# A change to a kernel

A Trainium2 kernel in Tile for eight cores. Each change is traced through the code before it is run; then its result is given, and at the end why.

## The inputs

From the reference program:

~~~python
D_MODEL = 1024
BATCH = 1
SEQ = 1024
DEPTH = 1
GRID_W = 64
CTX_LEN = 256
HEAD_DIM = 64
ATTN_HEADS = 8
ATTN_KV_HEADS = 2
GQA_GROUP = ATTN_HEADS // ATTN_KV_HEADS
RET_HEADS = 8
ATTN_WIDTH = ATTN_HEADS * HEAD_DIM
KV_WIDTH = ATTN_KV_HEADS * HEAD_DIM
RET_WIDTH = RET_HEADS * HEAD_DIM
MIX_WIDTH = ATTN_WIDTH + RET_WIDTH
IN_PROJ_WIDTH = ATTN_WIDTH + 2 * KV_WIDTH + 4 * RET_WIDTH
SPLITS = (ATTN_WIDTH, ATTN_WIDTH + KV_WIDTH, ATTN_WIDTH + 2 * KV_WIDTH,
          ATTN_WIDTH + 2 * KV_WIDTH + RET_WIDTH, ATTN_WIDTH + 2 * KV_WIDTH + 2 * RET_WIDTH,
          ATTN_WIDTH + 2 * KV_WIDTH + 3 * RET_WIDTH)
FFN_HIDDEN = -(-8 * D_MODEL // (3 * 256)) * 256
N_MOD = 6
QBLOCK = 128
RET_CHUNK = 128
ROPE_BASE = 10000.0
ATTN_SCALE = HEAD_DIM ** -0.5
EPS = 1e-6
kernel_name = 'hybrid_gqa_retention_dit_block'
_drawn_inputs = setup_float32
def setup_float32(seed: int = 0) -> dict:
    key = jax.random.key(0)
    ks = jax.random.split(key, 18)
    D = D_MODEL
    nrm = lambda k, shape: jax.random.normal(k, shape, jnp.float32)
    w = lambda k, shape, fan_in, g=1.0: nrm(k, shape) * (g * fan_in ** -0.5)
    gain = lambda k, shape: 1.0 + 0.05 * nrm(k, shape)
    gammas = 1.0 - 2.0 ** (-5.0 - jnp.arange(RET_HEADS, dtype=jnp.float32))
    base = jnp.log(-jnp.log(gammas))
    return {
        'x': nrm(ks[0], (BATCH, SEQ, D)),
        'c': nrm(ks[1], (BATCH, D)),
        'ctx': nrm(ks[2], (BATCH, CTX_LEN, D)),
        'c_ctx': nrm(ks[3], (D,)),
        'w_mod': w(ks[4], (DEPTH, D, N_MOD * D), D, 0.5),
        'b_mod': 0.02 * nrm(ks[5], (DEPTH, N_MOD * D)),
        'g_pre_mix': gain(ks[6], (DEPTH, D)),
        'g_post_mix': gain(ks[7], (DEPTH, D)),
        'g_pre_ffn': gain(ks[8], (DEPTH, D)),
        'g_post_ffn': gain(ks[9], (DEPTH, D)),
        'w_in': w(ks[10], (DEPTH, D, IN_PROJ_WIDTH), D),
        'q_norm_g': gain(ks[11], (DEPTH, HEAD_DIM)),
        'k_norm_g': gain(ks[12], (DEPTH, HEAD_DIM)),
        'ret_decay_fwd': base + 0.1 * nrm(ks[13], (DEPTH, RET_HEADS)),
        'ret_decay_bwd': base + 0.1 * nrm(ks[14], (DEPTH, RET_HEADS)),
        'w_out': w(ks[15], (DEPTH, MIX_WIDTH, D), MIX_WIDTH),
        'w_ffn_in': w(ks[16], (DEPTH, D, 2 * FFN_HIDDEN), D),
        'w_ffn_out': w(ks[17], (DEPTH, FFN_HIDDEN, D), FFN_HIDDEN),
    }
def setup_float32(seed=0):
    import zlib
    import numpy as np
    out = dict(_drawn_inputs(seed))
    spreads = {}
    factors = {'g_post_mix': 3.746,
     'g_pre_ffn': 2.991,
     'g_post_ffn': 3.8,
     'q_norm_g': 8.0,
     'k_norm_g': 8.0}
    for name, (base, spread) in spreads.items():
        noise = np.random.default_rng([zlib.crc32(name.encode()), seed]).standard_normal(out[name].shape)
        drawn = base * np.exp(spread * noise) if base else spread * noise
        out[name] = __import__('jax').numpy.asarray(drawn.astype(out[name].dtype))
    for name, factor in factors.items():
        out[name] = (out[name] * factor).astype(out[name].dtype)
    return out
def setup_inputs():
    return {k: jnp.asarray(v).astype(jnp.bfloat16) for k, v in setup_float32(0).items()}
~~~

## The kernel

This version passes the check below.

~~~python
import numpy as np
import concourse.bass as bass
from concourse import mybir
BF = mybir.dt.bfloat16
H16 = mybir.dt.float16
F32 = mybir.dt.float32
ACT = mybir.ActivationFunctionType
OP = mybir.AluOpType
AX = mybir.AxisListType
ET = mybir.EngineType
EPS = 1e-6
D = 1024
HID = 2816
ALL = [list(range(8))]
DEPTH = 3
WBUFS = 17
def input_shard_spec():
    eight = ("core_a", "core_b", "hbm")
    return {
        "x": (None, eight, None),
        "c": (None, eight),
        "c_ctx": (eight,),
        "w_mod": (None, eight, None),
    }
def _tables():
    import ml_dtypes
    n_freq = 16
    inv = 10000.0 ** (-np.arange(n_freq, dtype=np.float64) / n_freq)
    pos = np.arange(1024)
    ang = np.concatenate([(pos // 64)[:, None] * inv, (pos % 64)[:, None] * inv], axis=1)
    c, s = np.cos(ang), np.sin(ang)
    rope = np.concatenate([c, c, -s, s], axis=1).astype(np.float32)
    p = np.arange(128, dtype=np.float32)
    j, i = np.meshgrid(p, p, indexing="ij")
    posrow = np.concatenate([np.tile(p + 1, (64, 1)), np.tile(128 - p, (64, 1))], axis=0)
    posc = -np.stack([127 - p, p, 255 - p, 127 - p, p, 128 + p, p, p], axis=1)
    tab = np.concatenate([np.eye(128), np.maximum(i - j, 0), np.maximum(j - i, 0), posrow, posc], axis=1)
    return rope, tab.astype(ml_dtypes.bfloat16)
def kernel(tc, ins, outs):
    nc = tc.nc
    V, S, G, T = nc.vector, nc.scalar, nc.gpsimd, nc.tensor
    out = outs[0]
    rope_np, tab_np = _tables()
    rope_d = nc.inline_tensor(rope_np, name="rope_tab")
    tab_d = nc.inline_tensor(tab_np, name="const_tab")
    with (
        tc.sbuf_pool(name="cst", bufs=1) as cp,
        tc.sbuf_pool(name="wts", bufs=WBUFS) as wp,
        tc.sbuf_pool(name="wrk", bufs=2) as kp,
        tc.psum_pool(name="ps", bufs=8) as pp,
    ):
        n = [0]
        def sb(shape, dt, name, tag=None):
            return cp.tile(shape, dt, name=name, tag=tag or name)
        def tmp(shape, dt, tag, bufs=2):
            n[0] += 1
            return kp.tile(shape, dt, name=f"{tag}_{n[0]}", tag=tag, bufs=bufs)
        def psB(shape=(128, 512), dt=F32, hint="psB"):
            n[0] += 1
            return pp.tile(list(shape), dt, name=f"{hint}{n[0]}", tag="B", bufs=8)
        modr = sb([128, 8, 32], F32, "modr")
        modr2 = sb([128, 8, 32], F32, "modr2")
        KX = sb([65, 8, 256], H16, "KX")
        VX = sb([128, 8, 130], BF, "VX")
        KVr = sb([128, 8, 64], BF, "KVr")
        STr = sb([128, 8, 64], BF, "STr")
        OUTr = [sb([128, 8, 256], BF, f"OUTr{i}") for i in range(4)]
        with (
            tc.collective(
                replica_groups=ALL,
                shared_outs=[modr[:], modr2[:], KX[0:64], VX[:], KVr[:], STr[:]] + [o[:] for o in OUTr],
                sems=10,
            ) as cc,
            tc.manual_schedule(engines={ET.PE, ET.Activation, ET.DVE, ET.Pool, ET.SP}),
        ):
            sems = list(cc.sems)
            def bcast(dst, src, repeat=None, rearrange=None):
                s = sems.pop(0)
                kw = dict(repeat=repeat) if repeat else dict(rearrange=rearrange)
                inc = cc.remote_dma_broadcast_einops(dst, src, remote_sem=s, **kw)
                cc.wait_inc(s, inc, acquire=[dst])
            issued = []
            def dep(d, on, why):
                tc.add_manual_dep(d.ins, on.ins.name, mybir.DependencyInfo(mybir.DependencyClass.Sync, mybir.DependencyReason.DATA), reason=why)
            def wload(dst, src, after=None):
                d = nc.sync.dma_start(out=dst, in_=src)
                if len(issued) >= DEPTH:
                    dep(d, issued[-DEPTH], "pace the weight stream")
                if after is not None:
                    dep(d, after, "behind an exchange")
                issued.append(d)
            def wtile():
                n[0] += 1
                return wp.tile([128, 2048], BF, name=f"w{n[0]}", tag="w")
            def wpiece(src, after=None):
                t = wtile()
                wload(t[:].rearrange("p (k n) -> p k n", k=src.shape[1]) if len(src.shape) == 3 else t[:], src, after)
                return t
            def wblock(src, c0, after=None):
                return [wpiece(src[:, 4 * h:4 * h + 4, c0:c0 + 512], after if h == 0 else None) for h in range(2)]
            wmod = ins["w_mod"][0]
            win = ins["w_in"][0].rearrange("(k p) n -> p k n", p=128)
            wo = ins["w_out"][0].rearrange("(k p) n -> p k n", p=128)
            ccol = sb([128, 2], BF, "ccol")
            nc.sync.dma_start(out=ccol[:, 0:1], in_=ins["c"][:, :].rearrange("o p -> p o"))
            S.dma_start(out=ccol[:, 1:2], in_=ins["c_ctx"][:].unsqueeze(1))
            wm1 = wpiece(wmod[:, 0:2048])
            xt = sb([128, D], BF, "xt")
            nc.sync.dma_start(out=xt[:], in_=ins["x"][0])
            vecs = sb([80, 128], BF, "vecs")
            nc.sync.dma_start(out=vecs[0:48, :], in_=ins["b_mod"][0].rearrange("(r q) -> r q", q=128))
            for i, g in enumerate(("g_pre_mix", "g_post_mix", "g_pre_ffn", "g_post_ffn")):
                nc.sync.dma_start(out=vecs[48 + 8 * i:56 + 8 * i, :], in_=ins[g][0].rearrange("(r q) -> r q", q=128))
            S.preload_act_table_set("natural_log_exp_and_others")
            tab = sb([128, 520], BF, "tab")
            S.dma_start(out=tab[:], in_=tab_d[:, :])
            dec = sb([128, 18], BF, "dec")
            S.dma_start(out=dec[:, 0:8], in_=ins["ret_decay_fwd"][0].partition_broadcast(128))
            S.dma_start(out=dec[:, 8:16], in_=ins["ret_decay_bwd"][0].partition_broadcast(128))
            gqk = sb([128, 128], BF, "gqk")
            pid = nc.gpsimd.partition_id()
            ropet = sb([128, 128], F32, "ropet")
            G.dma_start(out=ropet[:], in_=rope_d[bass.ds(pid * 128, 128), :])
            G.dma_start(out=dec[:, 16:17], in_=ins["ret_decay_fwd"][0, bass.ds(pid, 1)].partition_broadcast(128))
            G.dma_start(out=dec[:, 17:18], in_=ins["ret_decay_bwd"][0, bass.ds(pid, 1)].partition_broadcast(128))
            KC = sb([65, 2, 256], H16, "KC")
            vpay = sb([128, 2, 65], BF, "vpay")
            VC = sb([128, 2, 2, 65], BF, "VC")
            V.memset(KX[64:65], 1.0)
            V.memset(KC[64:65], 1.0)
            V.memset(vpay[:, :, 64:65], 1.0)
            V.memset(VC[:, :, :, 64:65], 1.0)
            epst = sb([128, 1], F32, "epst")
            V.memset(epst[:], EPS)
            onet = sb([128, 1], F32, "onet")
            V.memset(onet[:], 1.0)
            ln8 = sb([128, 1], F32, "ln8")
            V.memset(ln8[:], float(np.log(0.125)))
            ident = tab[:, 0:128]
            identh = sb([128, 128], H16, "identh")
            def warm(ps, count):
                w = ps.shape[-1] if len(ps.shape) == 2 else None
                for _ in range(count):
                    T.matmul(ps[:, 0:512], ident, tab[:, 0:512], start=True, stop=True, skip_group_check=True)
            def rstd(ss, width):
                r = tmp([128, width], F32, f"rstd{width}", bufs=4)
                m = tmp([128, width], F32, f"ms{width}", bufs=4)
                S.activation(m[:], ss, ACT.Ln, bias=epst[:])
                S.activation(r[:], m[:], ACT.Exp, scale=-0.5)
                return r
            def sumsq(src, s):
                junk = tmp([128, D], BF, "junk", bufs=1)
                S.activation(junk[:, 0:src.shape[-1]], src, ACT.Square, scale=1.0 / 32, accum_out=s)
            csil = sb([128, 2], BF, "csil")
            ce = sb([128, 2], F32, "ce")
            S.activation(ce[:], ccol[:], ACT.Exp, scale=-1.0)
            V.tensor_scalar(ce[:], ce[:], 1.0, None, OP.add)
            V.reciprocal(ce[:], ce[:])
            V.tensor_tensor(csil[:], ce[:], ccol[:], OP.mult)
            V.tensor_copy(identh[:], ident)
            psm = psB([128, 16, 2])
            for b in range(16):
                T.matmul(psm[:, b, :], wm1[:, b * 128:(b + 1) * 128], csil[:], start=(b == 0), stop=True, skip_group_check=True)
            mod1 = sb([128, 32], F32, "mod1")
            gate = V.tensor_copy(mod1[:], psm[:].rearrange("p a b -> p (a b)"))
            bcast(modr[:], mod1[:], repeat="R p f -> S p R f")
            w_kv = [wtile()]
            for hf in range(2):
                wload(w_kv[0][:, 1024 * hf:1024 * hf + 1024].rearrange("p (k n) -> p k n", k=4), win[:, 4 * hf:4 * hf + 4, 512:768], gate)
            nc.sync.dma_start(out=gqk[:, 64:128], in_=ins["k_norm_g"][0].partition_broadcast(128))
            nc.sync.dma_start(out=gqk[:, 0:64], in_=ins["q_norm_g"][0].partition_broadcast(128))
            w_qa = wblock(win, 0)
            ct = sb([128, 2, D], BF, "ct", tag="s4a")
            wload(ct[:], ins["ctx"][0].rearrange("(t p) d -> p t d", p=128))
            def xhat(src):
                s = tmp([128, 1], F32, "ss", bufs=4)
                sumsq(src, s[:])
                r = rstd(s[:], 1)
                xh = tmp([128, D], H16, "xh", bufs=3)
                V.tensor_scalar(xh[:], src, r[:], None, OP.mult)
                return xh
            def transposes(xh):
                pt = psB([128, 8, 128], H16)
                for k in range(8):
                    T.transpose(pt[:, k, :], xh[:, k * 128:(k + 1) * 128], identh[:])
                return pt
            chT = sb([128, 8, 2, 128], H16, "chT")
            xh = xhat(xt[:])
            vT = sb([128, 80], F32, "vT")
            ptv = psB([128, 80], BF)
            T.transpose(ptv[:], vecs[0:80, :], tab[0:80, 0:80])
            S.activation(vT[:], ptv[:], ACT.Copy)
            ptx = [psB([128, 4, 128], H16) for _ in range(2)]
            for k in range(8):
                T.transpose(ptx[k // 4][:, k % 4, :], xh[:, k * 128:(k + 1) * 128], identh[:])
            m1 = sb([128, 2, 8, 2], F32, "m1")
            V.tensor_reduce(m1[:].rearrange("p a k v -> p (a k v)"), modr[:].rearrange("p r f -> p f r"), AX.X, OP.add)
            V.tensor_tensor(m1[:].rearrange("p a k v -> p (a k) v"), m1[:].rearrange("p a k v -> p (a k) v"),
                            vT[:, 0:16].unsqueeze(2).to_broadcast([128, 16, 2]), OP.add)
            Am = sb([128, 8, 2], F32, "Am")
            V.scalar_tensor_tensor(Am[:], m1[:, 1], 1.0, vT[:, 48:56].unsqueeze(2).to_broadcast([128, 8, 2]), OP.add, OP.mult)
            hT = sb([128, 8, 128], H16, "hT", tag="s2b")
            hcT = sb([128, 8, 256], H16, "hcT", tag="s4c")
            for k in range(8):
                if k < 4:
                    V.tensor_scalar(hT[:, k, :], ptx[0][:, k, :], Am[:, k, 0:1], m1[:, 0, k, 0:1], OP.mult, OP.add)
                else:
                    S.activation(hT[:, k, :], ptx[1][:, k - 4, :], ACT.Identity, scale=Am[:, k, 0:1], bias=m1[:, 0, k, 0:1])
            lg = sb([128, 18], F32, "lg")
            S.activation(lg[:, 0:16], dec[:, 0:16], ACT.Exp)
            lgcol = sb([128, 8], F32, "lgcol")
            A1 = sb([128, 8, 128], F32, "A1", tag="s4b")
            A2 = sb([128, 8, 128], F32, "A2", tag="s4a")
            D1 = sb([128, 8, 128], F32, "D1", tag="hid")
            b3 = lambda ap, m: ap.unsqueeze(m).to_broadcast([128, 8, 128])
            G.tensor_copy(lgcol[0:64, :], lg[0:64, 0:8])
            G.tensor_copy(lgcol[64:128, :], lg[64:128, 8:16])
            G.tensor_tensor(A1[:], b3(tab[:, 128:256], 1), b3(lg[:, 0:8], 2), OP.mult)
            Cq, Sq, Ck, Sk = (sb([128, 64], H16, f"rt{i}") for i in range(4))
            def rope_tab(Ct, St, o):
                V.tensor_tensor(Ct[:], ropet[:, 0:64], gqk[:, o:o + 64], OP.mult)
                V.tensor_tensor(St[:, 0:32], ropet[:, 64:96], gqk[:, o + 32:o + 64], OP.mult)
                V.tensor_tensor(St[:, 32:64], ropet[:, 96:128], gqk[:, o:o + 32], OP.mult)
            crs = []
            def ctx_stat(t):
                s = tmp([128, 1], F32, "ss", bufs=4)
                sumsq(ct[:, t, :], s[:])
                crs.append(rstd(s[:], 1))
            def ctx_hat(t):
                xh = tmp([128, D], H16, "xh", bufs=3)
                V.tensor_scalar(xh[:], ct[:, t, :], crs[t][:], None, OP.mult)
                ch.append(xh)
            ch = []
            rope_tab(Ck, Sk, 64)
            V.tensor_scalar(gqk[:, 0:64], gqk[:, 0:64], 0.125, None, OP.mult)
            rope_tab(Cq, Sq, 0)
            gkh = sb([128, 64], H16, "gkh")
            G.tensor_copy(gkh[:], gqk[:, 64:128])
            posc = sb([128, 8], F32, "posc")
            G.tensor_copy(posc[:], tab[:, 512:520])
            ropeb = sb([128, 2, 128], BF, "ropeb")
            G.tensor_copy(ropeb[:, 0, :], ropet[:])
            G.tensor_scalar(ropeb[:, 1, :], ropet[:], 0.125, None, OP.mult)
            def proj(w, ncol, lhs=None, pre=0):
                ps = psB([128, 512], hint="proj")
                warm(ps, pre)
                for k in range(8):
                    if len(w) == 2:
                        r = w[k // 4][:, (k % 4) * 512:(k % 4) * 512 + 512]
                    else:
                        r = w[0][:, k * 256:(k + 1) * 256]
                    T.matmul(ps[:, 0:ncol], hT[:, k, :] if lhs is None else lhs(k), r, start=(k == 0), stop=(k == 7))
                return ps
            def heads(ap):
                return ap.rearrange("p (h e) -> p h e", e=64)
            def squares(ps, H):
                sq = tmp([128, H, 64], F32, f"sq{H}", bufs=1 if H > 2 else 3)
                S.activation(sq[:], ps, ACT.Square, scale=0.125)
                return sq
            def head_ss(sq, H):
                ss = tmp([128, H], F32, f"ssh{H}", bufs=4)
                V.tensor_reduce(ss[:], sq[:], AX.X, OP.add)
                return ss
            def rope(dst, src, Ct, St, H, dt, tag, E=V):
                t1 = tmp([128, H, 64], dt, f"{tag}1", bufs=1)
                t2 = tmp([128, H, 64], dt, f"{tag}2", bufs=1)
                E.tensor_tensor(t1[:], src, Ct.unsqueeze(1).to_broadcast([128, H, 64]), OP.mult)
                for h in range(2):
                    E.tensor_tensor(t2[:, :, 32 * h:32 * h + 32], src[:, :, 32 - 32 * h:64 - 32 * h],
                                    St[:, 32 * h:32 * h + 32].unsqueeze(1).to_broadcast([128, H, 32]), OP.mult)
                E.tensor_tensor(dst, t1[:], t2[:], OP.add)
            pk = proj(w_kv, 256, pre=3)
            sq = squares(heads(pk[:, 0:128]), 2)
            kraw = tmp([128, 2, 64], H16, "kraw")
            S.activation(kraw[:], heads(pk[:, 0:128]), ACT.Copy)
            ss = head_ss(sq, 2)
            r = rstd(ss[:], 2)
            g_v = V.tensor_copy(vpay[:, :, 0:64], heads(pk[:, 128:256]))
            krope = tmp([128, 2, 64], H16, "krope")
            rope(krope[:], kraw[:], Ck[:], Sk[:], 2, H16, "rk")
            kn = tmp([128, 2, 64], H16, "kn")
            g_k = V.tensor_tensor(kn[:], krope[:], r[:].unsqueeze(2).to_broadcast([128, 2, 64]), OP.mult)
            pq = proj(w_qa, 512)
            sqq = squares(heads(pq[:]), 8)
            qraw = tmp([128, 8, 64], H16, "qraw", bufs=1)
            S.activation(qraw[:], heads(pq[:]), ACT.Copy)
            pt = psB([64, 2, 128], H16)
            for h in range(2):
                T.transpose(pt[:, h, :], kn[:, h, :], identh[:])
            kpay = sb([64, 256], H16, "kpay")
            V.tensor_copy(kpay[:], pt[:].rearrange("p a b -> p (a b)"))
            bcast(KX[0:64], kpay[:], repeat="R p f -> S p R f")
            bcast(VX[:], vpay[:].rearrange("p a b -> p (a b)"), repeat="R p f -> S p R f")
            w_kr = wblock(win, 1280)
            w_vr = wblock(win, 1792, g_k)
            w_own = sb([128, 8, 128], BF, "w_own")
            G.dma_start(out=w_own[:, :, 0:64], in_=win[:, :, bass.ds(pid * 64 + 1280, 64)])
            G.dma_start(out=w_own[:, :, 64:128], in_=win[:, :, bass.ds(pid * 64 + 1792, 64)])
            G.tensor_tensor(A2[:], b3(tab[:, 256:384], 1), b3(lg[:, 8:16], 2), OP.mult)
            G.tensor_tensor(A1[:], A1[:], A2[:], OP.add)
            G.tensor_tensor(D1[:], b3(tab[:, 384:512], 1), b3(lgcol[:], 2), OP.mult)
            w_gr = wblock(win, 2304)
            w_qr = wblock(win, 768)
            wm2 = [wpiece(wmod[:, 2048 * (1 + i):2048 * (2 + i)]) for i in range(2)]
            w_o = [wblock(wo, 512 * b) for b in range(2)]
            ssq = head_ss(sqq, 8)
            rq = rstd(ssq[:], 8)
            for t in range(2):
                ctx_stat(t)
            qrope = tmp([128, 8, 64], H16, "qrope", bufs=1)
            rope(qrope[:], qraw[:], Cq[:], Sq[:], 8, H16, "rq")
            qn = tmp([128, 8, 64], H16, "qn", bufs=1)
            V.tensor_tensor(qn[:], qrope[:], rq[:].unsqueeze(2).to_broadcast([128, 8, 64]), OP.mult)
            def context_h(ks, E):
                for k in ks:
                    src = chT[:, k].rearrange("p t q -> p (t q)")
                    if E is S:
                        S.activation(hcT[:, k, :], src, ACT.Identity, scale=Am[:, k, 1:2], bias=m1[:, 0, k, 1:2])
                    else:
                        E.tensor_scalar(hcT[:, k, :], src, Am[:, k, 1:2], m1[:, 0, k, 1:2], OP.mult, OP.add)
            dcT = sb([128, 8, 128], BF, "dcT")
            mask = sb([128, 8, 128], BF, "mask")
            def spin(count):
                warm(psB(hint="wm"), count)
            krr = sb([128, 8, 64], BF, "krr")
            kd = sb([128, 8, 2, 64], BF, "kd", tag="s2c")
            wk = sb([128, 8, 2], F32, "wk")
            vr = sb([128, 8, 64], BF, "vr")
            krw = tmp([128, 8, 64], BF, "krw", bufs=1)
            def ret_k():
                pkr = proj(w_kr, 512)
                S.activation(krw[:], heads(pkr[:]), ACT.Copy)
                rope(krr[:], krw[:], ropeb[:, 1, 0:64], ropeb[:, 1, 64:128], 8, BF, "rr", E=G)
                for d in range(2):
                    S.activation(wk[:, :, d], lg[:, 8 * d:8 * d + 8], ACT.Exp, scale=posc[:, d:d + 1])
                for d in range(2):
                    G.tensor_tensor(kd[:, :, d, :], krr[:], wk[:, :, d:d + 1].to_broadcast([128, 8, 64]), OP.mult)
            vrw = tmp([128, 8, 64], BF, "vrw", bufs=1)
            vsum = tmp([128, 8], F32, "vsum", bufs=1)
            QT = sb([65, 8, 128], H16, "QT")
            for hf in range(2):
                pt = psB([64, 4, 128], H16)
                for h in range(4):
                    T.transpose(pt[:, h, :], qn[:, 4 * hf + h, :], identh[:])
                if hf == 0:
                    V.tensor_copy(QT[0:64, 0:4], pt[:])
                else:
                    S.activation(QT[0:64, 4:8], pt[:], ACT.Copy)
            for t in range(2):
                ctx_hat(t)
            def ctx_T(t):
                ptc = transposes(ch[t])
                S.activation(chT[:, :, t, :], ptc[:], ACT.Copy)
            E1 = tmp([128, 8, 128], BF, "xh", bufs=3)
            def masks():
                S.activation(E1[:], A1[:], ACT.Exp, scale=-1.0)
                S.activation(dcT[:], D1[:], ACT.Exp, scale=-1.0)
                G.tensor_tensor(mask[:], E1[:], ident.unsqueeze(1).to_broadcast([128, 8, 128]), OP.add)
            def ret_v():
                pvr = proj(w_vr, 512)
                S.activation(vrw[:], heads(pvr[:]), ACT.Copy)
            def ret_vc():
                V.tensor_reduce(vsum[:], vrw[:], AX.X, OP.add)
                V.tensor_scalar(vsum[:], vsum[:], 1.0 / 64, None, OP.mult)
                G.tensor_tensor(vr[:], vrw[:], vsum[:].unsqueeze(2).to_broadcast([128, 8, 64]), OP.subtract)
            KXv = KX[:].rearrange("p r (v t) -> p r v t", v=2)
            mx3 = sb([128, 8, 3], F32, "mx3")
            mxn = sb([128, 8], H16, "mxn")
            def score_x(h, bs=(0, 1)):
                for b in bs:
                    ps = psB(hint="S")
                    T.matmul(ps[:], QT[0:64, h, :], KXv[0:64, 4 * b:4 * b + 4, h // 4, :], start=True, stop=True)
                    V.tensor_reduce(mx3[:, h, b:b + 1], ps[:], AX.X, OP.max)
            def score_c(h2):
                ps = psB([128, 2, 256], hint="SC")
                for u in range(2):
                    h = 2 * h2 + u
                    T.matmul(ps[:, u, :], QT[0:64, h, :], KC[0:64, h // 4, :], start=(u == 0), stop=True, skip_group_check=True)
                V.tensor_reduce(mx3[:, 2 * h2:2 * h2 + 2, 2], ps[:], AX.X, OP.max)
            def row_max(kv):
                hs = slice(4 * kv, 4 * kv + 4)
                mm = tmp([128, 4], F32, "mm")
                V.tensor_reduce(mm[:], mx3[:, hs, :], AX.X, OP.max)
                V.tensor_scalar(mxn[:, hs], mm[:], -1.0, None, OP.mult)
            def max_row(kv):
                hs = slice(4 * kv, 4 * kv + 4)
                pm = psB([128, 4, 128], hint="pm")
                for u in range(4):
                    T.matmul(pm[64:65, u, :], mxn[:, 4 * kv + u:4 * kv + u + 1], identh[:], start=(u == 0), stop=True, skip_group_check=True)
                S.activation(QT[64:65, hs, :], pm[64:65], ACT.Copy)
            mixT = sb([128, 8, 128], BF, "mixT")
            att = sb([128, 8, 64], BF, "att")
            def attend(kv, fill):
                hs = slice(4 * kv, 4 * kv + 4)
                po = psB([128, 4, 65], hint="po")
                pts = {}
                for kt in range(12):
                    if kt < 10:
                        ps = psB([128, 512], hint="ST")
                        kl = KC[:, kv, kt * 128:(kt + 1) * 128] if kt < 2 else KXv[:, kt - 2, kv, :]
                        T.matmul(ps[:], kl, QT[:, hs, :], start=True, stop=True)
                        PT = tmp([128, 4, 128], BF, "PT", bufs=4)
                        S.activation(PT[:], ps[:].rearrange("p (h q) -> p h q", h=4), ACT.Exp)
                        pts[kt] = PT
                    for f in fill.get(kt, ()):
                        f()
                    if kt > 1:
                        j = kt - 2
                        vv = VC[:, j, kv, :] if j < 2 else VX[:, j - 2, 65 * kv:65 * kv + 65]
                        for u in range(4):
                            T.matmul(po[:, u, :], pts[j][:, u, :], vv, start=(j == 0 and u == 0), stop=(j == 9), skip_group_check=True)
                return po
            def att_norm(kv, po):
                hs = slice(4 * kv, 4 * kv + 4)
                rs = tmp([128, 4, 1], F32, "rs")
                V.reciprocal(rs[:], po[:, :, 64:65])
                V.tensor_tensor(att[:, hs, :], po[:, :, 0:64], rs[:].to_broadcast([128, 4, 64]), OP.mult)
            def att_T(kv):
                pt = psB([128, 2, 128], BF)
                for j in range(2):
                    T.transpose(pt[:, j, :], att[:, 4 * kv + 2 * j:4 * kv + 2 * j + 2, :].rearrange("p a b -> p (a b)"), ident)
                S.activation(mixT[:, 2 * kv:2 * kv + 2, :], pt[:], ACT.Copy)
            knc = []
            def ctx_kv(t):
                pc = proj(w_kv, 256, lambda k, t=t: hcT[:, k, t * 128:(t + 1) * 128])
                sq = squares(heads(pc[:, 0:128]), 2)
                S.activation(VC[:, t, :, 0:64], heads(pc[:, 128:256]), ACT.Copy)
                ss = head_ss(sq, 2)
                cps[t] = (pc, rstd(ss[:], 2))
            cps = {}
            def ctx_kn(t):
                pc, r = cps[t]
                kc1 = tmp([128, 2, 64], H16, "kc1")
                V.tensor_tensor(kc1[:], heads(pc[:, 0:128]), r[:].unsqueeze(2).to_broadcast([128, 2, 64]), OP.mult)
                k2 = tmp([128, 2, 64], H16, "knc")
                V.tensor_tensor(k2[:], kc1[:], gkh[:].unsqueeze(1).to_broadcast([128, 2, 64]), OP.mult)
                knc.append(k2)
            def ctx_kT(t):
                pt = psB([64, 2, 128], H16)
                for h in range(2):
                    T.transpose(pt[:, h, :], knc[t][:, h, :], identh[:])
                S.activation(KC[0:64, :, t * 128:(t + 1) * 128], pt[:], ACT.Copy)
            kdc = sb([128, 2, 2, 64], BF, "kdc")
            vrc = sb([128, 2, 64], BF, "vrc")
            vcs = sb([128, 2], F32, "vcs")
            stf = sb([128, 8, 64], F32, "stf", tag="s2e")
            stb = sb([128, 8, 64], BF, "stb")
            wc = sb([128, 2, 2], F32, "wc")
            gam = sb([128, 1], F32, "gam")
            def own_tables():
                S.activation(lg[:, 16:18], dec[:, 16:18], ACT.Exp)
                for d in range(2):
                    S.activation(gam[64 * d:64 * d + 64, :], lg[64 * d:64 * d + 64, 16 + d:17 + d], ACT.Exp, scale=-128.0)
                    for t in range(2):
                        S.activation(wc[:, d, t:t + 1], lg[:, 16 + d:17 + d], ACT.Exp, scale=posc[:, 2 + 2 * d + t:3 + 2 * d + t], bias=ln8[:])
            def own_proj(t):
                po = psB([128, 128])
                for k in range(8):
                    T.matmul(po[:], hcT[:, k, t * 128:(t + 1) * 128], w_own[:, k, :], start=(k == 0), stop=(k == 7))
                for d in range(2):
                    S.activation(kdc[:, t, d, :], po[:, 0:64], ACT.Copy, scale=wc[:, d, t:t + 1])
                ops_[t] = po
            ops_ = {}
            def own_v(t):
                po = ops_[t]
                V.tensor_reduce(vcs[:, t:t + 1], po[:, 64:128], AX.X, OP.add)
                V.tensor_scalar(vcs[:, t:t + 1], vcs[:, t:t + 1], 1.0 / 64, None, OP.mult)
                V.tensor_scalar(vrc[:, t, :], po[:, 64:128], vcs[:, t:t + 1], None, OP.subtract)
            def own_state():
                st0 = psB([128, 64])
                for t in range(2):
                    T.matmul(st0[:], kdc[:, t].rearrange("p a b -> p (a b)"), vrc[:, t, :], start=(t == 0), stop=(t == 1))
                S.activation(stf[0:64, 0, :], st0[0:64, :], ACT.Copy)
                S.activation(stf[64:128, 0, :], st0[64:128, :], ACT.Copy)
            def send_kv():
                pkv = psB([128, 8, 64])
                for h in range(8):
                    T.matmul(pkv[:, h, :], kd[:, h].rearrange("p a b -> p (a b)"), vr[:, h, :], start=(h == 0), stop=True, skip_group_check=True)
                kvs = sb([128, 8, 64], BF, "kvs")
                S.activation(kvs[:], pkv[:], ACT.Copy)
                bcast(KVr[:], kvs[:], rearrange="R p S f -> S p R f")
            KVs = sb([128, 8, 64], BF, "KVs")
            def order_kv():
                G.tensor_copy(KVs[0:64], KVr[0:64])
                G.tensor_copy(KVs[64:128], KVr[64:128, ::-1, :])
            def scan():
                for c in range(7):
                    V.scalar_tensor_tensor(stf[:, c + 1, :], stf[:, c, :], gam[:], KVs[:, c, :], OP.mult, OP.add)
                V.tensor_copy(stb[0:64], stf[0:64])
                V.tensor_copy(stb[64:128], stf[64:128, ::-1, :])
                bcast(STr[:], stb[:], rearrange="R p S f -> S p R f")
            qrr = sb([128, 8, 64], BF, "qrr")
            qq = sb([128, 8, 2, 64], BF, "qq", tag="s2c")
            kT = sb([128, 4, 128], BF, "kTr")
            qT = sb([128, 8, 128], BF, "qTr", tag="s2d")
            qdT = sb([128, 8, 128], BF, "qdT")
            inn = sb([128, 2, 4, 128], BF, "inn")
            mod2 = sb([128, 32], F32, "mod2")
            gs = sb([128, 512], F32, "gs")
            def ret_q():
                pqr = proj(w_qr, 512)
                qrw = tmp([128, 8, 64], BF, "krw", bufs=1)
                S.activation(qrw[:], heads(pqr[:]), ACT.Copy)
                rope(qrr[:], qrw[:], ropeb[:, 0, 0:64], ropeb[:, 0, 64:128], 8, BF, "rr", E=G)
                G.tensor_copy(qq[:], qrr[:].unsqueeze(2).to_broadcast([128, 8, 2, 64]))
            def mod_2():
                psm = psB([128, 32])
                for b in range(32):
                    T.matmul(psm[:, b:b + 1], wm2[b // 16][:, (b % 16) * 128:(b % 16) * 128 + 128], csil[:, 0:1], start=(b == 0), stop=True, skip_group_check=True)
                S.activation(mod2[:], psm[:], ACT.Copy)
                bcast(modr2[:], mod2[:], repeat="R p f -> S p R f")
            th = tmp([128, 512], F32, "sl")
            gp = []
            def gate_p():
                pg = proj(w_gr, 512)
                gp.append(pg)
                V.tensor_scalar(th[:], pg[:], -80.0, None, OP.max)
            def gate_s():
                S.activation(th[:], th[:], ACT.Exp, scale=-1.0)
                S.activation(th[:], th[:], ACT.Ln, bias=onet[:])
                S.activation(th[:], th[:], ACT.Exp, scale=-1.0)
            def gate_m():
                V.tensor_tensor(gs[:], th[:], gp[0][:], OP.mult)
            def ret_kT():
                pt = psB([128, 4, 128], BF)
                for j in range(4):
                    T.transpose(pt[:, j, :], krr[:, 2 * j:2 * j + 2, :].rearrange("p a b -> p (a b)"), ident)
                S.activation(kT[:], pt[:], ACT.Copy)
            def ret_qT():
                pt = psB([128, 8, 128], BF)
                for h in range(8):
                    T.transpose(pt[:, h, :], qq[:, h].rearrange("p a b -> p (a b)"), ident)
                V.tensor_copy(qT[:], pt[:])
                V.tensor_tensor(qdT[:], qT[:], dcT[:], OP.mult)
            def inner(par):
                pi = psB([128, 4, 128])
                rows = slice(64 * par, 64 * par + 64)
                for j in range(4):
                    T.matmul(pi[:, j, :], kT[rows, j, :], qT[rows, 2 * j + par, :], start=(j == 0), stop=True, skip_group_check=True)
                V.tensor_tensor(inn[:, par], pi[:], mask[:].rearrange("p (j t) q -> p t j q", t=2)[:, par], OP.mult)
            m2 = sb([128, 32], F32, "m2")
            gmf = sb([128, 2, 8], BF, "gmf")
            Af = sb([128, 8], F32, "Af")
            def mod_2sum():
                V.tensor_reduce(m2[:], modr2[:].rearrange("p r f -> p f r"), AX.X, OP.add)
                V.tensor_tensor(m2[:], m2[:], vT[:, 16:48], OP.add)
                V.tensor_tensor(gmf[:, 0, :], m2[:, 0:8], vT[:, 56:64], OP.mult)
                V.tensor_tensor(gmf[:, 1, :], m2[:, 24:32], vT[:, 72:80], OP.mult)
                V.scalar_tensor_tensor(Af[:], m2[:, 16:24], 1.0, vT[:, 64:72], OP.add, OP.mult)
            def grow_mm(g):
                r = []
                for b in range(2):
                    ps = psB(hint="gr")
                    r.append(ps)
                    for k in range(4):
                        T.matmul(ps[:, 128 * k:128 * k + 128], gmf[:, g, 4 * b + k:4 * b + k + 1].to_broadcast([128, 128]), ident, start=(k == 0), stop=True, skip_group_check=True)
                return r
            def grow_ev(g, r):
                t = sb([128, D], BF, f"Grow{g}")
                for b in range(2):
                    V.tensor_copy(t[:, 512 * b:512 * b + 512], r[b][:])
                Grow.append(t)
            def grow(g):
                grow_ev(g, grow_mm(g))
            Grow = []
            prs = {}
            def ret_out():
                pr = psB([128, 8, 64])
                prs[0] = pr
                for h in range(8):
                    T.matmul(pr[:, h, :], inn[:, h % 2, h // 2, :], vr[:, h, :], start=(h == 0), stop=False, skip_group_check=True)
                for h in range(8):
                    T.matmul(pr[:, h, :], qdT[:, h, :], STr[:, h, :], start=False, stop=True, skip_group_check=True)
                prs[1] = squares(pr[:], 8)
            score_x(0)
            score_x(1)
            score_x(2)
            ret_k()
            score_x(3)
            ctx_T(0)
            ctx_T(1)
            own_tables()
            context_h((0, 1, 2, 3), V)
            context_h((4, 5, 6, 7), S)
            score_x(4)
            ret_v()
            masks()
            ctx_kv(0)
            score_x(5, (0,))
            ret_vc()
            ctx_kn(0)
            ctx_kv(1)
            score_x(5, (1,))
            ctx_kn(1)
            own_proj(0)
            own_proj(1)
            score_x(6)
            ctx_kT(0)
            ctx_kT(1)
            send_kv()
            score_c(0)
            score_c(1)
            row_max(0)
            gate_p()
            own_v(0)
            max_row(0)
            score_x(7)
            score_c(2)
            score_c(3)
            own_v(1)
            row_max(1)
            gate_s()
            gate_m()
            ret_q()
            po0 = attend(0, {2: [own_state, order_kv, scan], 3: [lambda: max_row(1)], 5: [ret_kT], 7: [mod_2]})
            att_norm(0, po0)
            po1 = attend(1, {1: [mod_2sum], 2: [ret_qT], 3: [lambda: att_T(0)], 4: [lambda: inner(0)], 5: [lambda: inner(1)], 6: [lambda: grow(0)]})
            ret_out()
            att_norm(1, po1)
            att_T(1)
            ss = head_ss(prs[1], 8)
            r = rstd(ss[:], 8)
            prg = sb([128, 8, 64], F32, "prg", tag="s2e")
            V.tensor_tensor(prg[:], prs[0][:], heads(gs[:]), OP.mult)
            retb = sb([128, 512], BF, "retb")
            V.tensor_tensor(heads(retb[:]), prg[:], r[:].unsqueeze(2).to_broadcast([128, 8, 64]), OP.mult)
            pm = [psB(hint="op") for _ in range(2)]
            def out_half(half, b):
                for k4 in range(4):
                    T.matmul(pm[b][:], mixT[:, 4 * half + k4, :], w_o[b][half][:, 512 * k4:512 * k4 + 512],
                             start=(half == 0 and k4 == 0), stop=(half == 1 and k4 == 3))
            out_half(0, 0)
            out_half(0, 1)
            pt = psB([128, 4, 128], BF)
            for j in range(4):
                T.transpose(pt[:, j, :], retb[:, 128 * j:128 * j + 128], ident)
            S.activation(mixT[:, 4:8, :], pt[:], ACT.Copy)
            out_half(1, 0)
            out_half(1, 1)
            xn = sb([128, D], F32, "xn", tag="s4a")
            nres = sb([128, D], F32, "nres", tag="s4b")
            def rstd_pair(srcs):
                p = tmp([128, 2], F32, "pair")
                sumsq(srcs[0], p[:, 0:1])
                sumsq(srcs[1], p[:, 1:2])
                e = tmp([128, 1], F32, "paire")
                V.tensor_scalar(e[:], p[:, 0:1], EPS, None, OP.add)
                m = tmp([128, 1], F32, "ms1", bufs=4)
                r = tmp([128, 1], F32, "rstd1", bufs=4)
                S.activation(m[:], p[:, 1:2], ACT.Ln, bias=e[:])
                S.activation(r[:], m[:], ACT.Exp, scale=-0.5)
                return r
            hv = [slice(0, 512), slice(512, 1024)]
            r = rstd_pair([pm[0][:], pm[1][:]])
            for b in range(2):
                V.tensor_tensor(nres[:, hv[b]], pm[b][:], Grow[0][:, hv[b]], OP.mult)
            for b in range(2):
                V.scalar_tensor_tensor(xn[:, hv[b]], nres[:, hv[b]], r[:], xt[:, hv[b]], OP.mult, OP.add)
            r = rstd_pair([xn[:, hv[0]], xn[:, hv[1]]])
            g1 = grow_mm(1)
            spin(14)
            xh = tmp([128, D], H16, "xh", bufs=3)
            V.tensor_scalar(xh[:, 0:512], xn[:, 0:512], r[:], None, OP.mult)
            S.activation(xh[:, 512:1024], xn[:, 512:1024], ACT.Copy, scale=r[:])
            hfT = sb([128, 8, 128], H16, "hfT", tag="s2a")
            for hf in range(2):
                pt = psB([128, 4, 128], H16)
                for k in range(4):
                    T.transpose(pt[:, k, :], xh[:, 512 * hf + k * 128:512 * hf + (k + 1) * 128], identh[:])
                for u in range(4):
                    k = 4 * hf + u
                    if hf:
                        S.activation(hfT[:, k, :], pt[:, u, :], ACT.Identity, scale=Af[:, k:k + 1], bias=m2[:, 8 + k:9 + k])
                    else:
                        V.tensor_scalar(hfT[:, k, :], pt[:, u, :], Af[:, k:k + 1], m2[:, 8 + k:9 + k], OP.mult, OP.add)
            S.preload_act_table(ACT.Silu)
            grow_ev(1, g1)
            wi = ins["w_ffn_in"][0].rearrange("(k p) n -> p k n", p=128)
            wf = ins["w_ffn_out"][0].rearrange("(k p) n -> p k n", p=128)
            hid = sb([128, 22, 128], BF, "hid")
            for j in range(6):
                nt = 4 if j < 5 else 2
                wab = []
                for o in (0, HID):
                    c0 = o + 512 * j
                    wab.append(wblock(wi, c0) if nt == 4 else [wpiece(wi[:, :, c0:c0 + 256])])
                pab = [psB([128, nt, 128]), psB([128, nt, 128])]
                for ab in range(2):
                    for t in range(nt):
                        for k in range(8):
                            if nt == 4:
                                l = wab[ab][k // 4][:, (k % 4) * 512 + t * 128:(k % 4) * 512 + t * 128 + 128]
                            else:
                                l = wab[ab][0][:, k * 256 + t * 128:k * 256 + t * 128 + 128]
                            T.matmul(pab[ab][:, t, :], l, hfT[:, k, :], start=(k == 0), stop=(k == 7))
                sl = tmp([128, nt, 128], F32, "sl")
                S.activation(sl[:], pab[0][:], ACT.Silu)
                V.tensor_tensor(hid[:, 4 * j:4 * j + nt, :], sl[:], pab[1][:], OP.mult)
            S.preload_act_table_set("natural_log_exp_and_others")
            py = [psB(hint="y") for _ in range(2)]
            for j in range(11):
                w2 = wpiece(wf[:, 2 * j:2 * j + 2, :])
                for u in range(2):
                    k = 2 * j + u
                    for b in range(2):
                        T.matmul(py[b][:], hid[:, k, :], w2[:, 1024 * u + 512 * b:1024 * u + 512 * b + 512],
                                 start=(k == 0), stop=(k == 21))
            r = rstd_pair([py[0][:], py[1][:]])
            for b in range(2):
                V.tensor_tensor(nres[:, hv[b]], py[b][:], Grow[1][:, hv[b]], OP.mult)
            yo = sb([128, D], BF, "yo", tag="s2b")
            for q in range(4):
                cs = slice(256 * q, 256 * q + 256)
                V.scalar_tensor_tensor(yo[:, cs], nres[:, cs], r[:], xn[:, cs], OP.mult, OP.add)
                bcast(OUTr[q][:], yo[:, cs], repeat="R p f -> S p R f")
            for q in range(4):
                nc.sync.dma_start(out=out[0].rearrange("(r p) d -> p r d", p=128)[:, :, 256 * q:256 * q + 256], in_=OUTr[q][:])
~~~

## The check

Each version is built for the chip and then run in the instruction-level simulator with its race detector on. The run must end, and the outputs must be finite and agree with the reference within bounds. A version can fail by a data race, a semaphore race, a deadlock, NaN or inf, wrong values, a read of memory that it has not written, or a refusal by the build. The simulator fills memory that was never written with NaN and refuses most reads of bytes that still belong to an earlier tile. Tile gives a tile its slot at its first write; tiles of one tag take their slots in the order in which the code first writes them, while other ready work may be reordered; a deadlock over slots is found when the kernel is built.

## Change 1, to the kernel above

~~~diff
--- before.py
+++ after.py
@@ -1,6 +1,7 @@
 import numpy as np
 import concourse.bass as bass
 from concourse import mybir
+from concourse.libnrt import PhysicalAddress, get_dma_mask_from_physical, logical_to_physical_core_id
 BF = mybir.dt.bfloat16
 H16 = mybir.dt.float16
 F32 = mybir.dt.float32
@@ -64,7 +65,7 @@
         VX = sb([128, 8, 130], BF, "VX")
         KVr = sb([128, 8, 64], BF, "KVr")
         STr = sb([128, 8, 64], BF, "STr")
-        OUTr = [sb([128, 8, 256], BF, f"OUTr{i}") for i in range(4)]
+        OUTr = [sb([128, 7, 256], BF, f"OUTr{i}") for i in range(4)]
         with (
             tc.collective(
                 replica_groups=ALL,
@@ -712,6 +713,22 @@
             for q in range(4):
                 cs = slice(256 * q, 256 * q + 256)
                 V.scalar_tensor_tensor(yo[:, cs], nres[:, cs], r[:], xn[:, cs], OP.mult, OP.add)
-                bcast(OUTr[q][:], yo[:, cs], repeat="R p f -> S p R f")
+            for arm in tc.SwitchCoreId([ET.Pool]):
+                rank = arm.logical % 8
+                phys = [logical_to_physical_core_id(arm.logical - rank + i, arm.node_id_4, trn_type="TRN2") for i in range(8)]
+                masks_ = [get_dma_mask_from_physical(p, phys[0]) for p in phys]
+                if rank == 0:
+                    for q in range(4):
+                        cc.wait_inc(sems[q], sum(bin(m).count("1") for m in masks_[1:]), acquire=[OUTr[q][:]])
+                else:
+                    pa = PhysicalAddress.from_phys(phys[0], node_id=arm.node_id_4)
+                    for q in range(4):
+                        cc.remote_dma(OUTr[q][:, rank - 1, :], yo[:, 256 * q:256 * q + 256], remote_sem=sems[q], pid=pa.pnc,
+                                      routing_id=pa.rid, dma_engine_mask=masks_[rank])
+            ov = out[0].rearrange("(r p) d -> p r d", p=128)
             for q in range(4):
-                nc.sync.dma_start(out=out[0].rearrange("(r p) d -> p r d", p=128)[:, :, 256 * q:256 * q + 256], in_=OUTr[q][:])
+                cs = slice(256 * q, 256 * q + 256)
+                S.dma_start(out=ov[:, 0, cs], in_=yo[:, cs])
+            for q in range(4):
+                cs = slice(256 * q, 256 * q + 256)
+                nc.sync.dma_start(out=ov[:, 1:8, cs], in_=OUTr[q][:])
~~~

### Trace

1. The diff, hunk by hunk.
- The import adds `PhysicalAddress`, `get_dma_mask_from_physical` and `logical_to_physical_core_id`.
- `OUTr[i]` goes from `[128, 8, 256]` to `[128, 7, 256]` BF, four tiles in the `bufs=1` pool. They are still listed in `shared_outs`.
- The four closing `bcast(OUTr[q][:], ...)` calls go. A `tc.SwitchCoreId([ET.Pool])` takes their place. Its rank 0 arm waits on `sems[q]`; its other arms send `yo` slices by `cc.remote_dma`.
- The store splits in two: `S.dma_start` of `yo` into `ov[:, 0, cs]`, and `nc.sync.dma_start` of `OUTr[q]` into `ov[:, 1:8, cs]`. Both stand outside the switch.

2. Space. Each `OUTr` tile falls from 8·256·2 = 4096 bytes per partition to 7·256·2 = 3584. Four tiles save 2048 bytes in all, and no tile is added. Space closes.

3. Semaphores. Are four left when `sems[0]` to `sems[3]` are indexed? `sems=10` gives ten. `bcast` pops one each for `modr`, `KX`, `VX`, `KVr`, `STr` and `modr2`, which makes six. `send_kv`, `scan` and `mod_2` each run once, `scan` and `mod_2` from the fill of `attend(0, ...)`. Four remain, and nothing pops after the removed calls. `sems[0..3]` are therefore distinct from the six used before, and one semaphore serves each quarter. Index range and reuse close.

4. Wait values. Rank 0 waits on `sems[q]` for `sum(bin(m).count("1") for m in masks_[1:])`, the engine counts of the seven senders' masks. Sender `rank` passes `dma_engine_mask=masks_[rank]`, which is built from the same `p` and `phys[0]`. If each engine in the mask posts one increment, the sum equals exactly seven complete arrivals, and no partial set can meet it. The Trainium skill's "DMA: Bandwidth & Descriptors" says that a completion increment is a count posted by the participating engines, and that only the full count means the data has landed. How `cc.remote_dma` counts for a masked transfer is not in the printed lines. Nothing printed contradicts the sum, so no fault is charged here.

5. Indices and shapes of the sends. Rank 1 writes `OUTr[q][:, 0, :]`, rank 4 writes `OUTr[q][:, 3, :]`, rank 7 writes `OUTr[q][:, 6, :]`. Each is `[128, 256]`, matched by `yo[:, 256*q:256*q+256]`. The seven planes are disjoint, so no two senders write the same bytes. The local store puts plane r-1 at row block r: `ov[:, 1:8, cs]` is `[128, 7, 256]`, the same shape as `OUTr[q][:]`. On rank 0, `ov[:, 0, cs]` takes `yo` of rank 0. The assembled output on rank 0 is in order.

6. Can a sender reach rank 0 before rank 0's `OUTr` is free? `OUTr` has its own tags `OUTr0` to `OUTr3` with one buffer, so no earlier tile lives there. Each core has also consumed `modr`, `KX` and `STr`, which carry rank 0's contribution, before it forms `yo`. Rank 0 has therefore started long before any send. An early overwrite closes.

7. Order of `yo`. `V.scalar_tensor_tensor(yo[:, cs], ...)` writes four quarters for q = 0 to 3. The Pool sends and the `S.dma_start` reads follow in code, and the framework tracks the read after write on `yo`. Two readers, the send and the local store, do not conflict. `yo` shares tag `s2b` with `hT`, whose last read lies in the retention and gate projections, far earlier. It closes.

8. Engines and memory. `S.dma_start` and `nc.sync.dma_start` move SBUF to DRAM in BF. Both operands start at a multiple of 2 bytes, no transpose or cast is involved, and partitions come from dim 0. The masked send is SBUF to SBUF. Nothing in these operands is illegal by a rule in the Trainium skill. `SwitchCoreId` inside a manual schedule rests on a builder whose lines are left out, so no verdict is drawn from it.

9. Who writes `OUTr` before the store reads it, core by core? On rank 0, the writers are the seven remote sends, and `cc.wait_inc(sems[q], ..., acquire=[OUTr[q][:]])` stands before the store. That core is served.

10. The same question on rank 1. Its arm is the `else`: it computes `pa` from `phys[0]` and sends to rank 0 only. `PhysicalAddress.from_phys(phys[0], ...)` is the sole destination for every rank. No core targets rank 1's `OUTr`. There is no `wait_inc` in this arm and no local memset. Yet the last loop is outside the switch:
`nc.sync.dma_start(out=ov[:, 1:8, cs], in_=OUTr[q][:])`
It runs on rank 1, as on ranks 4 and 7, for q = 0 to 3. Each trip reads 3584 bytes per partition that nothing has written.

11. Did any removed line write those bytes? The old `bcast(OUTr[q][:], yo[:, cs], repeat="R p f -> S p R f")` wrote every core's `OUTr` and attached a wait on every core. Its removal takes both the writer and the wait from seven cores, while the read stays. On those cores the bytes keep the fill, which is NaN by the check's own rule. The read is of never-written memory, and NaN then lands in seven eighths of that core's `out`.

12. Could the read be harmless because only core 0's output is compared? The printed lines show no output specification: `input_shard_spec` covers inputs only. The layout of the change suggests that a root-only output is intended. Which cores' `out` the check takes is not printed. The check nevertheless names a read of memory not written as a failure by itself, and such a read occurs on seven of eight cores on every schedule. An escape exists only if plain DMA copies of filled bytes are tolerated and the other cores' outputs are ignored.

13. Weighing. Space, semaphore supply, planes, and the ordering of `yo` close. The mask count and the switch rest on unseen builder lines. The one fault certain by the printed lines is that `OUTr` is read on ranks 1 to 7 with no writer. It is met at the closing sync stores, before any comparison of values, with NaN in those cores' outputs as its consequence. The forecast is a read of never-written memory, with a fair remaining chance that only core 0 counts and the version passes.

Verdict before the run: it reads memory that it has not written, or goes out of bounds (chance of passing: 36 in 100).

### Result

The version read memory that it had not written, or went out of bounds.

~~~text
concourse.bass_interp.WorkerFailure: Worker process crashed during simulation: 2 (exit code 1), 3 (exit code 1), 4 (exit code 1), 5 (exit code 1), 6 (exit code 1), 7 (exit code 1), 8 (exit code 1)
Worker 2 raised RuntimeError: Attempt to read data for sbuf tensor OUTr0_112 (id: 12) accessed memory that's uninitialized
(The other workers' errors are in this exception's `raised`, and on stderr.)
~~~

## Trying a fix

Step 10 found it. Workers 2 to 8 are likely ranks 1 to 7, counted from one; worker 2's `OUTr0` is the q = 0 source of `nc.sync.dma_start`. Only rank 0 receives planes, so the store belongs in its arm, on Pool, the switch's only engine, with `ov` defined earlier.

~~~diff
--- before.py
+++ after.py
@@ -714,4 +714,5 @@
                 cs = slice(256 * q, 256 * q + 256)
                 V.scalar_tensor_tensor(yo[:, cs], nres[:, cs], r[:], xn[:, cs], OP.mult, OP.add)
+            ov = out[0].rearrange("(r p) d -> p r d", p=128)
             for arm in tc.SwitchCoreId([ET.Pool]):
                 rank = arm.logical % 8
@@ -721,4 +722,6 @@
                     for q in range(4):
                         cc.wait_inc(sems[q], sum(bin(m).count("1") for m in masks_[1:]), acquire=[OUTr[q][:]])
+                    for q in range(4):
+                        G.dma_start(out=ov[:, 1:8, 256 * q:256 * q + 256], in_=OUTr[q][:])
                 else:
                     pa = PhysicalAddress.from_phys(phys[0], node_id=arm.node_id_4)
@@ -726,9 +729,5 @@
                         cc.remote_dma(OUTr[q][:, rank - 1, :], yo[:, 256 * q:256 * q + 256], remote_sem=sems[q], pid=pa.pnc,
                                       routing_id=pa.rid, dma_engine_mask=masks_[rank])
-            ov = out[0].rearrange("(r p) d -> p r d", p=128)
             for q in range(4):
                 cs = slice(256 * q, 256 * q + 256)
                 S.dma_start(out=ov[:, 0, cs], in_=yo[:, cs])
-            for q in range(4):
-                cs = slice(256 * q, 256 * q + 256)
-                nc.sync.dma_start(out=ov[:, 1:8, cs], in_=OUTr[q][:])
~~~

Ranks 1 to 7 no longer read `OUTr`, and rank 0's stores wait for the count announced in their own arm. No tile or semaphore is added. The remaining risks are the increments that a masked `cc.remote_dma` posts, a DMA on Pool inside the arm, and a check that takes `out` from a core other than rank 0, where seven row blocks now stay unwritten. The last weighs most, yet the change already presumed output on rank 0. Chance of passing: 72 in 100.

The patched version passed the check.

The run confirms that rank 0's arm can hold the `OUTr` stores and that the check passes though ranks 1 to 7 leave seven row blocks of `out` unwritten; the patched version was not run on a chip. The patch cures the fault: the read without a writer is gone. It gives up the sync queue for these stores. `S.dma_start` still puts each sender's own `yo` into row block 0 of its `out`.

## Why change 1 failed

The rule comes from the message: a plain DMA's read of uninitialized SBUF is refused, whatever becomes of the bytes. Before the change, the removed `bcast` filled the buffer on every core and declared the wait there. After it, the join of the switch only pads the count on ranks 1 to 7 up to that of rank 0's arm, so a store after the join can have its wait met there with no data behind it.

On a chip (not run) the DMA would copy leftover bytes into seven row blocks of `out` on seven cores. Rank 0's result would stand. Whether harm follows depends on whether the other cores' `out` is used; the printed code does not show that.

The trace in hindsight. Steps 10 and 11 decided it: the sole destination is `phys[0]`, and the store is outside the switch. The counts of 4096, 3584 and 2048 bytes, ten semaphores less six, and the planes recount correctly. Steps 11 and 13 are wrong about the consequence: the simulator refused the read itself, so no NaN landed in those cores' `out`. Step 12's doubt is settled in two parts: the plain DMA copy of unwritten bytes is not tolerated, and the patched version passes with seven row blocks left unwritten on ranks 1 to 7. Steps 4 and 8 rested on left-out builder lines; the patched version passes with the same mask count and switch form.

To carry over. When an all-core broadcast is replaced by sends to one core, check that every remaining read of the receive buffer runs only on the core that receives, or on a core where something else writes the bytes first, since the other cores lose the broadcast as their writer.
